# A change to a kernel

A Trainium2 kernel in Tile. Each change is traced through the code before it is run; then its result is given, and at the end why.

## The inputs

From the reference program:

~~~python
D_MODEL = 1024
BATCH = 1
SEQ = 2048
DEPTH = 1
ATTN_HEADS = 8
KV_HEADS = 2
Q_PER_KV = ATTN_HEADS // KV_HEADS
HEAD_DIM = 64
D_ATTN = ATTN_HEADS * HEAD_DIM
D_KV = KV_HEADS * HEAD_DIM
WINDOW = 128
BLOCK = 128
NUM_BUCKETS = 32
MAX_DISTANCE = 128
D_SSM = 512
SSM_GROUP = 16
N_SSM_GROUPS = D_SSM // SSM_GROUP
SSM_STATE = 64
N_DIRS = 2
N_BRANCHES = 2
EPS = 1e-6
NEG_INF = -1e30
D_IN = D_ATTN + 2 * D_KV + D_ATTN + 2 * D_SSM + N_BRANCHES * D_MODEL
SPLITS = (D_ATTN,
          D_ATTN + D_KV,
          D_ATTN + 2 * D_KV,
          2 * D_ATTN + 2 * D_KV,
          2 * D_ATTN + 2 * D_KV + D_SSM,
          2 * D_ATTN + 2 * D_KV + 2 * D_SSM)
D_MIX = D_MODEL
ATTN_HEADS_2 = 4
QK_NOPE_DIM = 128
QK_ROPE_DIM = 64
QK_HEAD_DIM = QK_NOPE_DIM + QK_ROPE_DIM
V_HEAD_DIM = 128
ATTN_WIDTH = ATTN_HEADS_2 * V_HEAD_DIM
Q_LORA_RANK = 256
KV_LORA_RANK = 128
ROPE_THETA = 10000.0
Q_BLOCK = 128
LRU_WIDTH = D_MIX - ATTN_WIDTH
LRU_HEADS = 4
CONV_WIDTH = 4
LRU_C = 8.0
def setup_inputs(seed=0):
    out = dict(first_inputs(seed))
    for name, value in second_inputs(seed + 1).items():
        if name != "x":
            out[name + "_2"] = value
    return out
def setup_inputs(seed=0):
    import zlib
    import numpy as np
    out = dict(_drawn_inputs(seed))
    spreads = {}
    factors = {'norm_gain': 5.748,
     'b_gate': 8.0,
     'attn_sink': 8.0,
     'ssm_a_re': 64.0,
     'ssm_a_im': 2.793,
     'ssm_log_dt': 2.903,
     'ssm_b_re': 3.746,
     'ssm_b_im': 3.616,
     'ssm_c_re': 3.399,
     'ssm_c_im': 3.391,
     'b_glu': 8.0,
     'norm1_g_2': 3.147,
     'q_a_norm_2': 7.001,
     'kv_a_norm_2': 4.613,
     'q_norm_2': 8.0,
     'k_norm_2': 8.0,
     'lru_ba_2': 28.549,
     'lru_bx_2': 20.953,
     'attn_out_norm_2': 11.848,
     'lru_out_norm_2': 11.089,
     'b_router_group_2': 17.292,
     'b_router_expert_2': 20.927,
     'conv_b_2': 2.756,
     'norm2_g_2': 4.729}
    for name, (base, spread) in spreads.items():
        noise = np.random.default_rng([zlib.crc32(name.encode()), seed]).standard_normal(out[name].shape)
        drawn = base * np.exp(spread * noise) if base else spread * noise
        out[name] = __import__('jax').numpy.asarray(drawn.astype(out[name].dtype))
    for name, factor in factors.items():
        out[name] = (out[name] * factor).astype(out[name].dtype)
    return out
~~~

## The kernel

This version passes the check below. Parts that the changes do not touch are left out, as marked.

~~~python
from contextlib import ExitStack
import numpy as np
import concourse.bass as bass
import concourse.bacc as bacc
import concourse.tile as tile
from concourse import mybir
from concourse.bass_utils import run_bass_kernel_spmd
F32 = mybir.dt.float32
F32R = mybir.dt.float32r
I32 = mybir.dt.int32
AF = mybir.ActivationFunctionType
OP = mybir.AluOpType
PSUM = bass.MemoryType.PSUM
DRAM = bass.MemoryType.DRAM
P = 128
S = 2048
D = 1024
NT = S // P
EPS = 1e-6
TWO_PI = 6.283185307179586
def f32(ap):
    return ap.bitcast(F32)
def dap(t, offset, ap):
    return bass.AP(tensor=t.tensor, offset=t.offset + offset, ap=ap)
class Kernel:
    def __init__(self, tc, a, out, dbg=None, stages=None):
        self.tc, self.nc, self.a, self.out, self.dbg, self.stages = tc, tc.nc, a, out, dbg or {}, stages
    def split(self, src, hi, lo, scale=None):
        nc = self.nc
        if scale is None:
            nc.scalar.copy(hi, src)
            nc.vector.tensor_tensor(lo, src, f32(hi), OP.subtract)
        else:
            nc.scalar.activation(hi, src, AF.Copy if isinstance(scale, float) else AF.Identity, scale=scale)
            nc.vector.scalar_tensor_tensor(lo, src, scale, f32(hi), op0=OP.mult, op1=OP.subtract)
    def mm3(self, ps, lh, ll, rh, rl, start, stop):
        mm = self.nc.tensor.matmul
        mm(ps, lh, rh, start=start, stop=False)
        mm(ps, lh, rl, start=False, stop=False)
        mm(ps, ll, rh, start=False, stop=stop)
    def rsqrt(self, y, v, pool, n, tag):
        nc = self.nc
        t = pool.tile([P, n], F32, name=f"rst_{tag}", bufs=2)
        nc.vector.tensor_scalar(t.bitcast(I32), v.bitcast(I32), 1, None, op0=OP.logical_shift_right)
        nc.vector.tensor_scalar(y.bitcast(I32), t.bitcast(I32), -1.0, float(0x5F3759DF), op0=OP.mult, op1=OP.add)
        for _ in range(3):
            if n == 1:
                nc.vector.scalar_tensor_tensor(t, y, v, y, op0=OP.mult, op1=OP.mult)
            else:
                nc.vector.tensor_tensor(t, y, y, OP.mult)
                nc.vector.tensor_tensor(t, t, v, OP.mult)
            nc.vector.tensor_scalar(t, t, -0.5, 1.5, op0=OP.mult, op1=OP.add)
            nc.vector.tensor_tensor(y, y, t, OP.mult)
    def build(self):
        tc, nc = self.tc, self.nc
        with ExitStack() as ctx:
            self.cst = cst = ctx.enter_context(tc.tile_pool(name="cst", bufs=1))
            self.ps = ctx.enter_context(tc.tile_pool(name="ps", bufs=1, space=PSUM))
            self.dr = ctx.enter_context(tc.tile_pool(name="dr", bufs=1, space=DRAM))
            from concourse.masks import make_identity
            self.ident = cst.tile([P, P], F32, name="ident")
            make_identity(nc, self.ident)
            self.f16 = cst.tile([P, 64], F32, name="f16")
            self.r16 = cst.tile([P, 64], F32, name="r16")
            self.qkvT = self.dram("qkvT", (768, S))
            self.u_d = self.dram("u_d", (P, 16, 512))
            self.zT = self.dram("zT", (1024, S))
            self.tgT = self.dram("tgT", (2048, S))
            self.g_d = self.dram("g_d", (32, P, 2, 17 * 16))
            self.we_d = self.dram("we_d", (32, P, 2, 2, P))
            self.k_d = self.dram("k_d", (32, 16, 496))
            self.attT = self.dram("attT", (512, S))
            self.yT = self.dram("yT", (512, S))
            self.bias_d = self.dram("bias_d", (8, P, 512))
            self.mod_d = self.dram("mod_d", (6, D))
            self.ssmT = self.dram("ssmT", (512, S))
            self.mT = self.dram("mT", (D, S))
            self.x1_d = self.dram("x1_d", (S, D))
            self.lruT = self.dram("lruT", (D, S))
            self.qnT = self.dram("qnT", (4, P, S))
            self.qrT = self.dram("qrT", (4, 64, S))
            self.knT = self.dram("knT", (4, P, S))
            self.krT = self.dram("krT", (4, 64, S))
            self.v_d = self.dram("v_d", (S, 512))
            self.mixT = self.dram("mixT", (D, S))
            self.h2_d = self.dram("h2_d", (S, D))
            self.ones = cst.tile([P, 1], F32, name="ones")
            nc.vector.memset(self.ones, 1.0)
            self.rs1 = cst.tile([P, NT], F32, name="rs1")
            for st in self.stages or ["p1", "p2a", "p2g", "p2b", "p2c", "p3", "p5", "p6", "p7", "p8"]:
# ... lines 91 to 96 stand in the diff
    def trps(self, shape=(P, 512)):
        return self.ps.tile(list(shape), F32, name="tr", tag="tr", bufs=2)
    def dram(self, name, shape):
        if name in self.dbg:
            return self.dbg[name]
        return self.dr.tile(list(shape), F32, name=name)
    def p1(self):
        tc, nc, a = self.tc, self.nc, self.a
        with ExitStack() as ctx:
            hp = ctx.enter_context(tc.tile_pool(name="hp", bufs=1))
            wp = ctx.enter_context(tc.tile_pool(name="wp", bufs=1))
            sm = ctx.enter_context(tc.tile_pool(name="sm", bufs=1))
            hh = hp.tile([P, 8, S], F32R, name="hh")
            hl = hp.tile([P, 8, S], F32R, name="hl")
            gain = sm.tile([P, 8], F32, name="gain")
            nc.sync.dma_start(gain, a["norm_gain"][0].rearrange("(k p) -> p k", p=P))
            bg = sm.tile([P, 16], F32, name="bg")
            nc.sync.dma_start(bg, a["b_gate"][0].rearrange("(k p) -> p k", p=P))
            nc.vector.tensor_scalar(bg, bg, 0.5, None, op0=OP.mult)
            x = a["x"][0]
            with tc.tile_pool(name="xp", bufs=1) as xp:
                for c in range(4):
                    xs = []
                    for i in range(4):
                        t = xp.tile([P, D], F32, name="x", bufs=6)
                        nc.sync.dma_start(t, x[(4 * c + i) * P:(4 * c + i + 1) * P, :])
                        junk = xp.tile([P, D], F32, name="junk", bufs=1)
                        v = xp.tile([P, 1], F32, name="v", bufs=4)
                        nc.scalar.activation(junk, t, AF.Square, scale=1.0 / 32.0, accum_out=v)
                        nc.vector.tensor_scalar(v, v, EPS, None, op0=OP.add)
                        r = xp.tile([P, 1], F32, name="r", bufs=4)
                        self.rsqrt(r, v, xp, 1, "x")
                        nc.vector.tensor_scalar(t, t, r, None, op0=OP.mult)
                        xs.append(t)
                    for k in range(8):
                        pt = self.trps()
                        for i in range(4):
                            nc.tensor.transpose(pt[:, i * P:(i + 1) * P], xs[i][:, k * P:(k + 1) * P], self.ident)
                        self.split(pt, hh[:, k, c * 512:(c + 1) * 512], hl[:, k, c * 512:(c + 1) * 512],
                                   scale=gain[:, k:k + 1])
            w_in = a["w_in"][0]
            def wload(c0, n):
                w = wp.tile([P, 8, n], F32, name="w", tag=f"w{n}", bufs=2)
                nc.sync.dma_start(w, w_in[:, c0:c0 + n].rearrange("(k p) n -> p k n", p=P))
                wh = wp.tile([P, 8, n], F32R, name="wh", tag=f"wh{n}", bufs=2)
                wl = wp.tile([P, 8, n], F32R, name="wl", tag=f"wl{n}", bufs=2)
                self.split(w, wh, wl)
                return wh, wl
            def coltile(c0, evac):
                wh, wl = wload(c0, P)
                for t in range(4):
                    pm = self.mmps()
                    for k in range(8):
                        self.mm3(pm, wh[:, k], wl[:, k], hh[:, k, t * 512:(t + 1) * 512],
                                 hl[:, k, t * 512:(t + 1) * 512], k == 0, k == 7)
                    evac(t, pm)
            def ev_copy(dst, r0):
                def f(t, pm):
# ... lines 155 to 157 left out
                    else:
                        nc.scalar.copy(o, pm)
# ... lines 160 to 176 left out
            with tc.tile_pool(name="up", bufs=1) as up:
# ... lines 178 to 183 left out
                for s in range(16):
# ... lines 185 to 188 left out
                    nc.scalar.copy(o, pm)
                    nc.sync.dma_start(self.u_d[:, 15 - s, :], o)
            with tc.tile_pool(name="mo", bufs=1) as mo:
                self.modulation(mo)
            with tc.tile_pool(name="cb", bufs=1) as cb:
                self.s5_tables(cb)
                with tc.tile_pool(name="cg", bufs=1) as cg:
# ... lines 196 to 204 left out
    def trig(self, pool, turns, cos, sin, tag):
# ... lines 206 to 209 left out
        nc.vector.tensor_scalar(n, turns, big, big, op0=OP.add, op1=OP.subtract)
        nc.vector.tensor_tensor(turns, turns, n, OP.subtract)
# ... lines 212 to 222 left out
    def exp_wide(self, pool, x):
# ... lines 224 to 228 left out
        nc.vector.tensor_scalar(n, n, big, None, op0=OP.subtract)
# ... lines 230 to 233 left out
        ni = pool.tile(sh, I32, name="xwi", tag="xwi", bufs=1)
        nc.vector.tensor_copy(ni, n)
        nc.vector.tensor_tensor(x, e, ni.bitcast(F32), OP.mult)
    def s5_tables(self, cb):
# ... lines 238 to 246 left out
        with tc.tile_pool(name="cb0", bufs=1) as c0:
            R = lambda n, w=64: c0.tile([64, w], F32, name=n)
            are, aim, dt = R("are"), R("aim"), R("dt", 1)
# ... lines 250 to 253 left out
            rd, tu, den = R("rd"), R("tu"), R("den")
            nc.vector.tensor_scalar(rd, are, dt, None, op0=OP.mult)
            nc.vector.tensor_scalar(tu, aim, dt, 1.0 / TWO_PI, op0=OP.mult, op1=OP.mult)
            t, em1, sn, h, cs, ct = R("t"), R("em1"), R("sn"), R("h"), R("cs"), R("ct")
# ... lines 258 to 262 left out
            nc.vector.tensor_scalar(t, tu, big, big, op0=OP.add, op1=OP.subtract)
            nc.vector.tensor_tensor(tu, tu, t, OP.subtract)
# ... lines 265 to 268 left out
            br, bi = R("br"), R("bi")
            nc.vector.tensor_tensor(br, em1, cs, OP.mult)
            nc.vector.tensor_tensor(br, br, h, OP.subtract)
# ... lines 272 to 276 left out
            cr, ci = R("cr"), R("ci")
# ... lines 278 to 283 left out
            nc.vector.tensor_tensor(ci, ci, t, OP.subtract)
# ... lines 285 to 301 left out
            nc.vector.tensor_scalar(t, self.f16, big, big, op0=OP.add, op1=OP.subtract)
            nc.vector.tensor_tensor(self.f16, self.f16, t, OP.subtract)
# ... lines 304 to 306 left out
            for d in range(2):
                sl = slice(32 * d, 32 * d + 32)
# ... lines 309 to 329 left out
                nc.vector.tensor_tensor(zs, zs, t1, OP.subtract)
# ... lines 331 to 336 left out
            for d in range(2):
                cre = a["ssm_c_re"][0, d].rearrange("g c p -> (g c) p")
                cim = a["ssm_c_im"][0, d].rearrange("g c p -> (g c) p")
                for q in range(4):
# ... lines 341 to 348 left out
                    gs = slice(32 * d + 8 * q, 32 * d + 8 * q + 8)
# ... lines 350 to 353 left out
    def s5_group_consts(self, cb, g):
# ... lines 355 to 382 left out
        nc.scalar.copy(we.rearrange("p d h n -> p (d h n)"), pt)
# ... lines 384 to 391 left out
        nc.scalar.copy(k, pk[:16, :496])
# ... lines 393 to 399 left out
    def p2a(self):
        tc, nc, a = self.tc, self.nc, self.a
        with ExitStack() as ctx:
            kp = ctx.enter_context(tc.tile_pool(name="kp", bufs=1))
            self.attn_setup(kp)
            ap = ctx.enter_context(tc.tile_pool(name="ap", bufs=1))
            sp = ctx.enter_context(tc.tile_pool(name="sp", bufs=1))
# ... lines 407 to 411 left out
    def attn_setup(self, kp):
# ... lines 413 to 416 left out
        self.KH = kp.tile([P, 2, S], F32R, name="KH")
        self.KL = kp.tile([P, 2, S], F32R, name="KL")
        with tc.tile_pool(name="as", bufs=1) as t0:
# ... lines 420 to 434 left out
            for kv in range(2):
                for c in range(2):
# ... lines 437 to 440 left out
                    sl = slice(c * 1024, (c + 1) * 1024)
# ... lines 442 to 447 left out
    def load_v(self, ap, n):
# ... lines 449 to 454 left out
        for kv in range(2):
            s = slice(kv * 64, kv * 64 + 64)
            self.split(pt[:, s], vh[:, kv, s], vl[:, kv, s])
    def attn_block(self, kp, ap, n):
# ... lines 459 to 470 left out
        for kv in range(2):
# ... lines 472 to 477 left out
            nc.vector.scalar_tensor_tensor(q[64:], q2[64:], 0.125, f32(q[64:]), op0=OP.mult, op1=OP.subtract)
# ... lines 479 to 488 left out
            ds = ap.tile([P, 4], F32, name="ds", bufs=2)
            nc.vector.tensor_tensor(ds, self.sinkb[:, kv * 4:kv * 4 + 4], m, OP.subtract)
            nc.vector.tensor_scalar(m, m, -1.0, None, op0=OP.mult)
            nc.scalar.activation(ds, ds, AF.Exp)
            for j in range(4):
                nc.scalar.activation(s[:, j, :W], s[:, j, :W], AF.Exp, bias=m[:, j:j + 1], accum_out=den[:, j:j + 1])
            nc.vector.tensor_tensor(den, den, ds, OP.add)
# ... lines 496 to 511 left out
    def s5_setup(self, sp):
# ... lines 513 to 521 left out
        self.xh = [sp.tile([P, 2, 4, 130], F32R, name=f"xh{i}") for i in range(2)]
        self.xl = [sp.tile([P, 2, 4, 130], F32R, name=f"xl{i}") for i in range(2)]
        for t in self.xh + self.xl:
# ... lines 525 to 527 left out
    def s5_batch(self, sp, b):
# ... lines 529 to 533 left out
        fv = self.f16.rearrange("p (d g) -> p d g", d=2)[:, :, G0:G0 + 4]
# ... lines 535 to 539 left out
        nc.gpsimd.tensor_tensor(ang, fv[:, :, :, None].to_broadcast(sh), self.kk[:, None, None, :].to_broadcast(sh), OP.mult)
        self.trig(sp, flat(ang), flat(cos), flat(sin), "rot")
        dec = sp.tile(sh, F32, name="dec", bufs=1)
        nc.scalar.copy(dec, rv[:, :, :, None].to_broadcast(sh))
# ... lines 544 to 550 left out
        for i in range(4):
# ... lines 552 to 554 left out
            wh = sp.tile([P, 2, 2, P], F32R, name="wh", bufs=1)
            wl = sp.tile([P, 2, 2, P], F32R, name="wl", bufs=1)
            nc.scalar.copy(wh, we)
            nc.gpsimd.tensor_tensor(wl, we, f32(wh), OP.subtract)
# ... lines 559 to 569 left out
            for d in range(2):
                for h in range(2):
                    self.mm3(pe[:, d * P:(d + 1) * P], wh[:, d, h], wl[:, d, h], uh[:, h], ul[:, h], h == 0, h == 1)
            nc.scalar.copy(E[:, :, i], pe[:, :256].rearrange("p (d k) -> p d k", d=2))
# ... lines 574 to 578 left out
        for c in range(2):
            sl = slice(c * 512, (c + 1) * 512)
# ... lines 581 to 588 left out
        for c in range(2):
            sl = slice(c * 512, (c + 1) * 512)
# ... lines 591 to 594 left out
        nc.vector.tensor_tensor(t, Z, t, OP.subtract)
        xh, xl = self.xh[b % 2], self.xl[b % 2]
        for d in range(2):
            o = 1 - d
            self.split(t[:, d], xh[:, d, :, o:o + P], xl[:, d, :, o:o + P])
        if b % 2 == 0:
            self.yb = sp.tile([P, 16, P], F32, name="yb", bufs=1)
        for i in range(4):
# ... lines 603 to 608 left out
            nc.scalar.copy(Th, T)
            nc.gpsimd.tensor_tensor(Tl, T, f32(Th), OP.subtract)
# ... lines 611 to 614 left out
            nc.scalar.copy(Gh, G)
            nc.gpsimd.tensor_tensor(Gl, G, f32(Gh), OP.subtract)
# ... lines 617 to 620 left out
            for d in range(2):
                j = 16 * (1 - d)
                self.mm3(py[:, :256], xh[:, d, i, d:d + P], xl[:, d, i, d:d + P], Gh[:, d, j:j + 256], Gl[:, d, j:j + 256], False, d == 1)
            c0 = (g % 8) * 16
            nc.scalar.copy(self.yb[:, :, c0:c0 + 16], py[:, :256].rearrange("p (t c) -> p t c", c=16))
        if b % 2 == 1:
            self.s5_out(sp, b // 2)
    def s5_out(self, sp, q):
        nc = self.nc
        for c in range(4):
# ... lines 631 to 635 left out
            nc.scalar.copy(y, pt)
# ... lines 637 to 645 left out
    def modulation(self, mo):
# ... lines 647 to 653 left out
        for q in range(6):
# ... lines 655 to 665 left out
            for h in range(2):
                sl = slice(h * 512, h * 512 + 512)
# ... lines 668 to 670 left out
            nc.sync.dma_start(self.mod_d[q:q + 1], row)
    def load_split(self, pool, src, k, n, tag, scale=None, sbufs=2):
        nc = self.nc
        wh = pool.tile([P, k, n], F32R, name=f"{tag}h")
        wl = pool.tile([P, k, n], F32R, name=f"{tag}l")
        for i in range(k):
            w = pool.tile([P, n], F32, name=f"{tag}s", bufs=sbufs)
            nc.sync.dma_start(w, src[i * P:(i + 1) * P, :])
            self.split(w, wh[:, i], wl[:, i], scale=None if scale is None else scale[:, i:i + 1])
        return wh, wl
    def p2g(self):
        tc, nc, a = self.tc, self.nc, self.a
        with tc.tile_pool(name="gp", bufs=1) as gp:
            wh, wl = self.load_split(gp, a["w_glu"][0], 4, 512, "wg")
# ... lines 685 to 687 left out
            for t in range(4):
                ts = slice(t * 512, t * 512 + 512)
# ... lines 690 to 697 left out
                for j in range(4):
                    pm = self.mmps()
                    js = slice(j * P, j * P + P)
                    for k in range(4):
                        self.mm3(pm, wh[:, k, js], wl[:, k, js], yh[:, k], yl[:, k], k == 0, k == 3)
# ... lines 703 to 707 left out
    def p2b(self):
        tc, nc, a = self.tc, self.nc, self.a
        with tc.tile_pool(name="bp", bufs=1) as bp:
            wa = self.load_split(bp, a["w_branch_attn"][0], 4, D, "wa", sbufs=1)
            ws = self.load_split(bp, a["w_branch_ssm"][0], 4, D, "ws", sbufs=1)
            for t in range(4):
                ts = slice(t * 512, t * 512 + 512)
# ... lines 715 to 723 left out
                for j in range(8):
                    js = slice(j * P, j * P + P)
                    m = []
                    for i, ((wh, wl), (hi, lo)) in enumerate(zip((wa, ws), ops)):
# ... lines 728 to 730 left out
                        for k in range(4):
                            self.mm3(pm, wh[:, k, js], wl[:, k, js], hi[:, k], lo[:, k], k == 0, k == 3)
# ... lines 733 to 736 left out
    def p2c(self):
        tc, nc, a = self.tc, self.nc, self.a
        with tc.tile_pool(name="op", bufs=1) as op:
            wh, wl = self.load_split(op, a["w_out"][0], 8, D, "wo")
            gn = op.tile([P, D], F32, name="gn")
            nc.sync.dma_start(gn, dap(a["final_norm_gain"], 0, [[0, P], [1, D]]))
            for t in range(8):
# ... lines 744 to 749 left out
                for i in range(2):
# ... lines 751 to 753 left out
                    for h in range(2):
                        hs = slice(h * 512, h * 512 + 512)
                        pm = self.mmps()
                        for k in range(8):
                            ks = slice(i * P, i * P + P)
                            self.mm3(pm, mh[:, k, ks], ml[:, k, ks], wh[:, k, hs], wl[:, k, hs], k == 0, k == 7)
# ... lines 760 to 773 left out
    def row_bcast(self, pool, src, offset, n, name):
        t = pool.tile([P, n], F32, name=name)
        self.nc.sync.dma_start(t, dap(src, offset, [[0, P], [1, n]]))
        return t
# ... lines 778 to 781 left out
    def rope_tables(self, pp):
# ... lines 783 to 785 left out
        with self.tc.tile_pool(name="rt", bufs=1) as rt:
            pi = rt.tile([P, NT], I32, name="pi")
# ... lines 788 to 790 left out
            inv = self.row_bcast(rt, a["c_inv"], 0, 32, "inv")
# ... lines 792 to 797 left out
            nc.vector.tensor_scalar(n, n, big, None, op0=OP.subtract)
# ... lines 799 to 805 left out
    def p3(self):
        tc, nc, a = self.tc, self.nc, self.a
        with ExitStack() as ctx:
            rp = ctx.enter_context(tc.tile_pool(name="rp", bufs=1))
            self.rope_tables(rp)
            pp = ctx.enter_context(tc.tile_pool(name="pp", bufs=1))
            w_in = a["w_in_2"][0]
            gain = self.col_load(pp, a["norm1_g_2"], 0, 8, "gain")
            shift = self.col_load(pp, self.mod_d, 0, 8, "shift")
            sc = self.col_load(pp, self.mod_d, D, 8, "scale")
            nc.vector.scalar_tensor_tensor(gain, sc, 1.0, gain, op0=OP.add, op1=OP.mult)
            qg = self.row_bcast(pp, a["q_norm_2"], 0, 192, "qg")
            kg = self.row_bcast(pp, a["k_norm_2"], 0, 192, "kg")
            qa = self.col_load(pp, a["q_a_norm_2"], 0, 2, "qa")
            ka = self.col_load(pp, a["kv_a_norm_2"], 0, 1, "ka")
            wh = pp.tile([P, 8, 1472], F32R, name="wh")
            wl = pp.tile([P, 8, 1472], F32R, name="wl")
            for c0, n in ((0, 448), (448, 512), (960, 512)):
                for k in range(8):
                    w = pp.tile([P, n], F32, name="ws", tag="ws", bufs=2)
                    nc.sync.dma_start(w, w_in[k * P:k * P + P, c0:c0 + n])
                    self.split(w, wh[:, k, c0:c0 + n], wl[:, k, c0:c0 + n])
            wq = self.load_split(pp, a["w_q_b_2"][0], 2, 768, "wq", scale=qa, sbufs=1)
            wkv = self.load_split(pp, a["w_kv_b_2"][0], 1, D, "wk", scale=ka, sbufs=1)
            for c in range(4):
# ... lines 831 to 839 left out
                for k in range(8):
# ... lines 841 to 845 left out
                    nc.scalar.copy(hh[:, k], v)
                    nc.gpsimd.tensor_tensor(hl[:, k], v, f32(hh[:, k]), OP.subtract)
                for i in range(4):
                    pm = self.mmps()
                    for k in range(8):
                        ks = slice(i * P, i * P + P)
                        self.mm3(pm[:, :448], hh[:, k, ks], hl[:, k, ks], wh[:, k, :448], wl[:, k, :448], k == 0, k == 7)
                    self.mla_prep(pp, 4 * c + i, pm, wq, wkv, qg, kg)
                for j in range(8):
                    pm = self.mmps()
                    js = slice(448 + j * P, 576 + j * P)
                    for k in range(8):
                        self.mm3(pm, wh[:, k, js], wl[:, k, js], hh[:, k], hl[:, k], k == 0, k == 7)
                    o = pp.tile([P, 512], F32, name="ev", bufs=2)
                    nc.scalar.copy(o, pm)
                    nc.sync.dma_start(self.lruT[j * P:j * P + P, c * 512:c * 512 + 512], o)
    def mla_prep(self, pp, n, pm, wq, wkv, qg, kg):
# ... lines 863 to 881 left out
        for h in range(2):
            p = self.mmps()
            for k in range(2):
                ks, hs = slice(k * P, k * P + P), slice(h * 384, h * 384 + 384)
                self.mm3(p[:, :384], lh[:, ks], ll[:, ks], wq[0][:, k, hs], wq[1][:, k, hs], k == 0, k == 1)
            pq.append(p)
        for h in range(2):
            p = self.ps.tile([P, 512], F32, name="aux", tag="aux", bufs=2)
            hs = slice(h * 512, h * 512 + 512)
# ... lines 891 to 907 left out
        for j in range(2):
            nc.scalar.copy(vv[:, 2 * j:2 * j + 2], pk[j].rearrange("p (o x) -> p o x", o=2)[:, :, 128:])
# ... lines 910 to 916 left out
        x1, x2 = qn[:, :, 128:160], qn[:, :, 160:192]
        k1, k2 = lat[:, 384:416], lat[:, 416:448]
        for dst, kdst, p1, p2, o2, ka, kb in ((ro[:, :4, :32], kro[:, :32], x1, x2, OP.subtract, k1, k2),
                                              (ro[:, :4, 32:], kro[:, 32:], x2, x1, OP.add, k2, k1)):
# ... lines 921 to 927 left out
        ts = slice(n * P, n * P + P)
        for i, dst in enumerate((self.qnT, self.knT, None)):
# ... lines 930 to 934 left out
            nc.scalar.copy(o, pt)
            ov = o.rearrange("p (h t) -> p h t", h=4)
            if dst is not None:
                nc.sync.dma_start(dst[:, :, ts].rearrange("h p t -> p h t"), ov)
            else:
                for half in range(2):
                    hs = slice(half * 64, half * 64 + 64)
                    nc.sync.dma_start(self.qrT.rearrange("(j o) p t -> o p j t", o=2)[half, :, :, ts], ov[hs, :2])
                    nc.sync.dma_start(self.krT.rearrange("(j o) p t -> o p j t", o=2)[half, :, :, ts], ov[hs, 2:])
    def p5(self):
        tc, nc, a = self.tc, self.nc, self.a
        with ExitStack() as ctx:
            kp = ctx.enter_context(tc.tile_pool(name="mkp", bufs=1))
            ap = ctx.enter_context(tc.tile_pool(name="map", bufs=1))
            lp = ctx.enter_context(tc.tile_pool(name="mlp", bufs=1))
# ... lines 950 to 960 left out
    def mla_head_load(self, kp, ap, h):
        nc = self.nc
        self.KN = [kp.tile([P, S], F32R, name=f"kn{i}", bufs=1) for i in "hl"]
        self.KR = [kp.tile([P, S], F32R, name=f"kr{i}", bufs=1) for i in "hl"]
        self.VV = [kp.tile([P, NT, P], F32R, name=f"vv{i}", bufs=1) for i in "hl"]
        for c in range(4):
            cs = slice(c * 512, c * 512 + 512)
# ... lines 968 to 977 left out
    def mla_chunk(self, ap, h, qc):
        nc = self.nc
        scale = 192 ** -0.5
        cs = slice(qc * 512, qc * 512 + 512)
# ... lines 982 to 990 left out
        nc.scalar.copy(qr, f)
        nc.vector.tensor_tensor(qr[64:], f[64:], f32(qr[64:]), OP.subtract)
        sc = []
        for i in range(4):
            qs = slice(i * P, i * P + P)
            s = ap.tile([P, S], F32, name="s", bufs=5)
            m = ap.tile([P, 4], F32, name="m", bufs=3)
            W = qc * 512 + (i + 1) * P
            for c in range(qc + 1):
                w = 512 if c < qc else (i + 1) * P
                ks = slice(c * 512, c * 512 + w)
                pm = self.mmps()
                self.mm3(pm[:, :w], qh[:, qs], ql[:, qs], self.KN[0][:, ks], self.KN[1][:, ks], True, False)
                nc.tensor.matmul(pm[:, :w], qr[:, qs], self.KR[0][:, ks], start=False, stop=False)
                nc.tensor.matmul(pm[:, :w], qr[:, qs], self.KR[1][:, ks], start=False, stop=True)
                mk = self.mk[:, :512] if c < qc else self.mk[:, 1024 - w:]
                nc.vector.tensor_tensor_reduce(s[:, ks], pm[:, :w], mk, 1.0, -3e38 if c == 0 else m[:, c - 1:c],
# ... lines 1008 to 1028 left out
        nc.scalar.copy(out, po)
        nc.sync.dma_start(self.mixT[h * P:h * P + P, cs], out)
    def lru_setup(self, lp):
        nc, a = self.nc, self.a
        col = lambda nm, src: self.col_load(lp, src, 0, 4, nm)
        self.cb = col("cb", a["conv_b_2"])
        self.cw = [self.col_load(lp, a["conv_w_2"], i * 512, 4, f"cw{i}") for i in range(4)]
        self.ba, self.bx = col("ba", a["lru_ba_2"]), col("bx", a["lru_bx_2"])
        for b in (self.ba, self.bx):
            nc.vector.tensor_scalar(b, b, 0.5, None, op0=OP.mult)
        lam = col("lam", a["lru_lambda_2"])
# ... lines 1040 to 1057 left out
        pi = lp.tile([P, 512], I32, name="posi")
        self.rz = lp.tile([P, S], F32, name="rz")
# ... lines 1060 to 1063 left out
        for nm, key in (("a", "lru_wa_2"), ("x", "lru_wx_2")):
            f = lp.tile([P, 4, P], F32, name="gwf", bufs=1)
            nc.sync.dma_start(f, a[key][0].rearrange("h i j -> i h j"))
            wh = lp.tile([P, 4, P], F32R, name=f"gw{nm}h")
            wl = lp.tile([P, 4, P], F32R, name=f"gw{nm}l")
            self.split(f, wh, wl)
            self.gw[nm] = wh, wl
    def lru_head(self, lp, h):
        nc = self.nc
        col = lambda x: x[:, h:h + 1]
        big = lambda nm: lp.tile([P, S], F32, name=nm, bufs=1)
        v, av, bv = big("lv"), big("la"), big("lb")
        for c in range(4):
            cs = slice(c * 512, c * 512 + 512)
# ... lines 1078 to 1085 left out
            nc.scalar.activation(xc, x[:, 3:515], AF.Identity, bias=col(self.cb), scale=col(self.cw[3]))
            for i in range(3):
                nc.vector.scalar_tensor_tensor(xc, x[:, i:i + 512], col(self.cw[i]), xc, op0=OP.mult, op1=OP.add)
            xh, xl = t("lxh", 1, F32R), t("lxl", 1, F32R)
            nc.scalar.copy(xh, xc)
            nc.gpsimd.tensor_tensor(xl, xc, f32(xh), OP.subtract)
            pa = self.mmps()
            self.mm3(pa, self.gw["a"][0][:, h], self.gw["a"][1][:, h], xh, xl, True, True)
            ra = t("ra")
            nc.scalar.activation(ra, pa, AF.Tanh, bias=col(self.ba), scale=0.5)
            px = self.mmps()
            self.mm3(px, self.gw["x"][0][:, h], self.gw["x"][1][:, h], xh, xl, True, True)
            ri = t("ri")
            nc.scalar.activation(ri, px, AF.Tanh, bias=col(self.bx), scale=0.5)
            nc.vector.tensor_scalar(ra, ra, 1.0, col(self.c4), op0=OP.add, op1=OP.mult)
# ... lines 1101 to 1114 left out
        for c in range(4):
            cs = slice(c * 512, c * 512 + 512)
# ... lines 1117 to 1126 left out
    def p6(self):
        tc, nc, a = self.tc, self.nc, self.a
        with tc.tile_pool(name="qp", bufs=1) as qp:
# ... lines 1130 to 1132 left out
            wh, wl = self.load_split(qp, a["w_out_2"][0], 8, D, "wo2", scale=gain)
            g1 = self.row_bcast(qp, self.mod_d, 2 * D, D, "g1")
            sh = self.row_bcast(qp, self.mod_d, 3 * D, D, "sh2")
            sc = self.row_bcast(qp, self.mod_d, 4 * D, D, "sc2")
            gn = self.row_bcast(qp, a["norm2_g_2"], 0, D, "gn2")
# ... lines 1138 to 1146 left out
            for t in range(8):
# ... lines 1148 to 1166 left out
                for i in range(2):
                    n = 2 * t + i
                    ks = slice(i * P, i * P + P)
                    x = qp.tile([P, D], F32, name="x1", bufs=2)
                    nc.sync.dma_start(x, self.x1_d[n * P:n * P + P, :])
                    for h in range(2):
                        hs = slice(h * 512, h * 512 + 512)
                        pm = []
                        for b in range(2):
                            p = self.mmps()
                            for k in range(4):
                                self.mm3(p, mh[:, 4 * b + k, ks], ml[:, 4 * b + k, ks], wh[:, 4 * b + k, hs], wl[:, 4 * b + k, hs], k == 0, k == 3)
# ... lines 1179 to 1193 left out
                    nc.sync.dma_start(self.h2_d[n * P:n * P + P, :], hx)
                    for k in range(0, 8, 4):
# ... lines 1196 to 1199 left out
                        self.split(pv, hT[0][:, k:k + 4, ks], hT[1][:, k:k + 4, ks])
# ... lines 1201 to 1209 left out
    def p7(self):
        tc, nc, a = self.tc, self.nc, self.a
        cst = self.cst
        NB, NC = 4, 160
        self.idx = cst.tile([P, NC], I32, name="idx")
        self.sidx = cst.tile([P, NC], I32, name="sidx")
        self.roww = cst.tile([P, NC], F32, name="roww")
        self.nbi = cst.tile([P, 32], I32, name="nbi")
        self.tli = cst.tile([P, 40], I32, name="tli")
        with tc.tile_pool(name="rp", bufs=1) as rp:
            t = lambda nm, *w, dt=F32, bufs=1: rp.tile([P, *w], dt, name=nm, bufs=bufs)
            V, G = nc.vector, nc.gpsimd
            bc = lambda ap, *sh: ap.to_broadcast([P, *sh])
            io = t("io", NC)
            G.iota(io, pattern=[[1, NC]], base=0, channel_multiplier=0, allow_small_or_imprecise_dtypes=True)
# ... lines 1225 to 1236 left out
            V.tensor_tensor(ge, z, bc(gm[:, :, None], NT, 4), OP.subtract)
# ... lines 1238 to 1258 left out
            V.tensor_tensor(us, m8[:, :, 0], m8[:, :, 1], OP.subtract)
# ... lines 1260 to 1266 left out
                V.tensor_tensor(M[:, k], bc(io[:, None, :32], NT, 32), bc(e[:, k, :, None], NT, 32), OP.is_equal)
            Ms = t("Ms", NT, 32, dt=F32R)
            V.tensor_tensor(Ms, M[:, 0], M[:, 1], OP.add)
            Mf = Ms.rearrange("p n e -> p (n e)")
            pc, pt = self.mmps(), self.mmps()
            nc.tensor.matmul(pt, on, Mf, start=True, stop=True)
            nc.tensor.matmul(pc, lo, Mf, start=True, stop=True)
            of = t("of", NT + 1, 32)
            V.memset(of[:, 0], 0.0)
            pt3 = pt.rearrange("p (n e) -> p n e", e=32)
            for n in range(NT):
                V.tensor_tensor(of[:, n + 1], of[:, n], pt3[:, n], OP.add)
            ci, nb, nf, tb = t("ci", 32, dt=I32), t("nb", 32, dt=I32), t("nf", 32), t("tb", 33)
            V.tensor_copy(ci, of[:, NT])
            V.tensor_scalar(nf, of[:, NT], 127.0, None, op0=OP.add)
            V.tensor_copy(ci, nf)
            V.tensor_scalar(nb, ci, 7, None, op0=OP.arith_shift_right)
            V.tensor_copy(self.nbi, nb)
            V.tensor_copy(nf, nb)
            V.tensor_scalar(nf, nf, float(-NB), 0.0, op0=OP.add, op1=OP.max)
            one = t("one", 32)
            V.memset(one, 1.0)
            V.memset(tb[:, 0:1], 0.0)
            V.tensor_tensor_scan(tb[:, 1:], one, nf, 0.0, op0=OP.mult, op1=OP.add)
            te, tf = t("te", 32, 32), t("tf", 33)
            V.tensor_tensor(te, bc(tb[:, None, 1:], 32, 32), bc(io[:, :32, None], 32, 32), OP.is_le)
            V.tensor_reduce(tf[:, :32], te, mybir.AxisListType.X, OP.add)
            V.tensor_copy(tf[:, 32:33], tb[:, 32:33])
            V.tensor_copy(self.tli[:, :33], tf)
            Q = t("Q", NT, 32)
            V.tensor_tensor(Q, of[:, :NT], pc.rearrange("p (n e) -> p n e", e=32), OP.add)
            V.scalar_tensor_tensor(Q, bc(tb[:, None, :32], NT, 32), 8192.0, Q, op0=OP.mult, op1=OP.add)
            V.tensor_tensor(M, M, bc(Q[:, None], 2, NT, 32), OP.mult)
            val, vi = t("val", 2, NT), t("vi", 2, NT, dt=I32)
            V.tensor_reduce(val, M, mybir.AxisListType.X, OP.add)
            V.tensor_copy(vi, val)
            ri, bi, ti = t("ri", 2, NT, dt=I32), t("bi", 2, NT, dt=I32), t("ti", 2, NT, dt=I32)
            rf, bf, tt, fl = t("rf", 2, NT), t("bf", 2, NT), t("tt", 2, NT), t("fl", 2, NT)
            V.tensor_scalar(ri, vi, 127, None, op0=OP.bitwise_and)
            V.tensor_scalar(bi, vi, 7, 63, op0=OP.arith_shift_right, op1=OP.bitwise_and)
            V.tensor_scalar(ti, vi, 13, None, op0=OP.arith_shift_right)
            V.tensor_copy(rf, ri)
            V.tensor_copy(bf, bi)
            V.tensor_copy(tt, ti)
            V.tensor_scalar(e, e, float(NB), None, op0=OP.mult)
            V.tensor_scalar(fl, bf, float(NB), None, op0=OP.is_ge)
            V.tensor_tensor(tt, tt, e, OP.subtract)
            V.scalar_tensor_tensor(tt, tt, float(32 * NB - NB), fl, op0=OP.add, op1=OP.mult)
            V.tensor_tensor(bf, bf, e, OP.add)
            V.tensor_tensor(bf, bf, tt, OP.add)
            X3 = t("X3", 3, 2, NT)
            V.tensor_copy(X3[:, 0], bc(tok[:, None], 2, NT))
            wr = t("wr", 2, NT, dt=F32R)
            V.tensor_copy(wr, w)
            V.tensor_copy(X3[:, 1], f32(wr))
            V.tensor_tensor(X3[:, 2], w, f32(wr), OP.subtract)
            pl = self.ps.tile([P, 512], F32, name="aux", tag="aux", bufs=2)
            for i in range(2 * NT):
                k, n = divmod(i, NT)
                R = rp.tile([P, P], F32R, name="R", bufs=3)
                V.tensor_scalar(R, io[:, :P], rf[:, k, n:n + 1], None, op0=OP.is_equal)
                A = rp.tile([P, 3, NC], F32R, name="A", bufs=3)
                for j in range(3):
                    V.tensor_scalar(A[:, j], io, bf[:, k, n:n + 1], X3[:, j, k, n:n + 1], op0=OP.is_equal, op1=OP.mult)
                nc.tensor.matmul(pl[:, :3 * NC], R, A.rearrange("p a b -> p (a b)"), start=i == 0, stop=i == 2 * NT - 1)
            g = t("g", NC)
            V.tensor_scalar(g, pl[:, :NC], -1.0, 0.0, op0=OP.add, op1=OP.max)
            V.tensor_copy(self.idx, g)
            pd = t("pd", 1)
            V.tensor_scalar(pd, pid, float(S + 1), None, op0=OP.add)
            V.tensor_scalar(g, pl[:, :NC], 0.0, pd, op0=OP.is_equal, op1=OP.mult)
            g2 = t("g2", NC)
            V.tensor_scalar(g2, pl[:, :NC], -1.0, None, op0=OP.add)
            V.tensor_tensor(g2, g2, g, OP.add)
            V.tensor_copy(self.sidx, g2)
            V.tensor_copy(self.roww, pl[:, NC:2 * NC])
# ... lines 1343 to 1383 stand in the diff
                dh, dl = wh[:, :8, i * 256:i * 256 + 256], wl[:, :8, i * 256:i * 256 + 256]
            else:
                nc.sync.dma_start(f.rearrange("p (k n) -> p k n", k=2), w3[i].rearrange("(k p) n -> p k n", p=P))
                fv = f.rearrange("p (k n) -> p k n", k=4)
                dh, dl = wh[:, 8:12], wl[:, 8:12]
            nc.scalar.copy(dh, fv)
            if i == 2:
                nc.gpsimd.tensor_tensor(dl, fv, f32(dh), OP.subtract)
# ... lines 1392 to 1405 stand in the diff
            pt = self.trps()
# ... lines 1407 to 1412 stand in the diff
        s = ep.tile([P, 256], F32, name="s", bufs=2)
        nc.scalar.activation(s, pm[:, :256], AF.Tanh, scale=0.5)
        nc.vector.scalar_tensor_tensor(s, s, 1.0, pm[:, :256], op0=OP.add, op1=OP.mult)
        nc.vector.tensor_tensor(s, s, pm[:, 256:], OP.mult)
        pt = self.trps()
        for j in range(2):
            nc.tensor.transpose(pt[:, j * P:(j + 1) * P], s[:, j * P:(j + 1) * P], self.ident)
        sh = ep.tile([P, 2, P], F32R, name="sh", bufs=2)
        sl = ep.tile([P, 2, P], F32R, name="sl", bufs=2)
        self.split(pt[:, :256].rearrange("p (j t) -> p j t", j=2), sh, sl, scale=0.5)
        y = ep.tile([P, D], F32, name="y", bufs=2)
        for h in range(2):
            po = self.mmps()
            for k in range(2):
                self.mm3(po, sh[:, k], sl[:, k], wh[:, 8 + 2 * k + h], wl[:, 8 + 2 * k + h], k == 0, k == 1)
            hs = slice(h * 512, h * 512 + 512)
            nc.vector.scalar_tensor_tensor(y[:, hs], po, roww, self.g2[:, hs], op0=OP.mult, op1=OP.mult)
        nc.gpsimd.indirect_dma_start(out=self.out, out_offset=bass.IndirectOffsetOnAxis(ap=sidx, axis=0),
                                     in_=y, in_offset=None, compute_op=OP.add)
def constants():
    rel = np.arange(512) - 255
    n = np.abs(rel)
    nf = np.maximum(n, 1).astype(np.float32)
    large = 8 + (np.log(nf / np.float32(8)) / np.float32(np.log(16.0)) * np.float32(8)).astype(np.int32)
    bucket = (rel > 0) * 16 + np.where(n < 8, n, np.minimum(large, 15))
    oh = (bucket[None, :] == np.arange(32)[:, None]) & (n <= 128)[None, :]
    inv = np.float32(1.0) / np.float32(10000.0) ** (np.arange(0, 64, 2, dtype=np.float32) / np.float32(64))
    return {"c_inv": inv.astype(np.float32)[None, :], "c_bucket": oh.astype(np.float32),
            "c_mask": np.where(n <= 128, 0.0, -1e30).astype(np.float32)[None, :]}
def kernel(**inputs):
    nc = bacc.Bacc("TRN2", target_bir_lowering=False, num_devices=1)
    arrays, aps = {}, {}
    for name, value in {**inputs, **constants()}.items():
        v = np.ascontiguousarray(value)
        arrays[f"in_{name}"] = v
        aps[name] = nc.dram_tensor(f"in_{name}", v.shape, mybir.dt.from_np(v.dtype), kind="ExternalInput").ap()
    out = nc.dram_tensor("out_y", (S + P, D), F32, kind="ExternalOutput").ap()
    with tile.TileContext(nc) as tc:
        Kernel(tc, aps, out).build()
    r = run_bass_kernel_spmd(nc, [arrays], core_ids=[0])
    return r.results[0]["out_y"][:S].reshape(1, S, D)
~~~

## The check

Each version is built for the chip and then run in the instruction-level simulator with its race detector on. The run must end, and the outputs must be finite and agree with the reference within bounds. A version can fail by a data race, a semaphore race, a deadlock, NaN or inf, wrong values, a read of memory that it has not written, or a refusal by the build. The simulator fills memory that was never written with NaN and refuses most reads of bytes that still belong to an earlier tile. Tile gives a tile its slot at its first write; tiles of one tag take their slots in the order in which the code first writes them, while other ready work may be reordered; a deadlock over slots is found when the kernel is built.

## Change 1, to the kernel above

~~~diff
--- before.py
+++ after.py
@@ -91,6 +91,11 @@
                 if st == "p6":
                     self.cst = ctx.enter_context(tc.tile_pool(name="cst2", bufs=1))
                     self.lg = self.cst.tile([P, NT, 36], F32, name="lg")
+                if st == "p7":
+                    self.ep = ctx.enter_context(tc.tile_pool(name="ep", bufs=1))
+                    a = self.a
+                    self.w3 = (a["w_gate_2"][0], a["w_up_2"][0], a["w_down_2"][0])
+                    self.w_next = self.expert_weights(self.ep, [w[0] for w in self.w3])
                 getattr(self, st)()
     def mmps(self, shape=(P, 512)):
         return self.ps.tile(list(shape), F32, name="mm", tag="mm", bufs=4)
@@ -1343,41 +1348,52 @@
             V.tensor_tensor(self.roww, self.roww, pl[:, 2 * NC:3 * NC], OP.add)
     def p8(self):
         tc, nc, a = self.tc, self.nc, self.a
-        ET = mybir.EngineType
-        with tc.tile_pool(name="ep", bufs=1) as ep:
-            self.g2 = self.row_bcast(ep, self.mod_d, 5 * D, D, "g2b")
-            pad = ep.tile([P, D], F32, name="pad")
-            nc.vector.memset(pad, 0.0)
-            nc.sync.dma_start(self.out[S:S + P, :], pad)
-            w3 = (a["w_gate_2"][0], a["w_up_2"][0], a["w_down_2"][0])
-            for e in range(32):
-                nb = nc.values_load(self.nbi[0:1, e:e + 1], min_val=0, max_val=16)
-                wts = self.expert_weights(ep, [w[e] for w in w3])
-                self.expert_block(ep, wts, 4 * e)
-                with tc.If(nb > 1):
-                    self.expert_block(ep, wts, 4 * e + 1)
-                    with tc.If(nb > 2):
-                        self.expert_block(ep, wts, 4 * e + 2)
-                        with tc.If(nb > 3):
-                            self.expert_block(ep, wts, 4 * e + 3)
-            nt = nc.values_load(self.tli[0:1, 32:33], min_val=0, max_val=32)
-            with tc.For_i(0, nt, 1) as i:
-                ti = ep.tile([P, 2], I32, name="ti")
-                tw = ep.tile([P, 1], F32, name="tw")
-                te = ep.tile([1, 1], I32, name="te")
-                nc.vector.tensor_copy(ti[:, 0:1], self.idx[:, bass.ds(128 + i, 1)])
-                nc.vector.tensor_copy(ti[:, 1:2], self.sidx[:, bass.ds(128 + i, 1)])
-                nc.vector.tensor_copy(tw, self.roww[:, bass.ds(128 + i, 1)])
-                nc.vector.tensor_copy(te, self.tli[0:1, bass.ds(i, 1)])
-                er = nc.sync.value_load(te[0:1, 0:1], min_val=0, max_val=31)
-                wts = self.expert_weights(ep, [w[bass.ds(er, 1)].rearrange("o k n -> (o k) n") for w in w3])
-                self.expert_block(ep, wts, None, ti[:, 0:1], ti[:, 1:2], tw)
+        ep = self.ep
+        g2 = self.row_bcast(ep, self.mod_d, 5 * D, D, "g2b")
+        self.g2 = g2
+        pad = ep.tile([P, D], F32, name="y", bufs=2)
+        nc.vector.memset(pad, 0.0)
+        nc.sync.dma_start(self.out[S:S + P, :], pad)
+        w3 = self.w3
+        wts = self.w_next
+        x0 = self.gather(ep, 0)
+        xt = self.expert_x(ep, x0)
+        for e in range(32):
+            nb = nc.values_load(self.nbi[0:1, e:e + 1], min_val=0, max_val=16)
+            x1 = self.gather(ep, 4 * e + 1)
+            xn = self.gather(ep, 4 * e + 4) if e < 31 else None
+            self.expert_mlp(ep, wts, xt, *self.row_cols(4 * e))
+            if e < 31:
+                xt = self.expert_x(ep, xn)
+                wn = self.expert_weights(ep, [w[e + 1] for w in w3])
+            with tc.If(nb > 1):
+                self.expert_mlp(ep, wts, self.expert_x(ep, x1), *self.row_cols(4 * e + 1))
+                with tc.If(nb > 2):
+                    self.expert_block(ep, wts, 4 * e + 2)
+                    with tc.If(nb > 3):
+                        self.expert_block(ep, wts, 4 * e + 3)
+            if e < 31:
+                wts = wn
+        nt = nc.values_load(self.tli[0:1, 32:33], min_val=0, max_val=32)
+        with tc.For_i(0, nt, 1) as i:
+            ti = ep.tile([P, 2], I32, name="ti")
+            tw = ep.tile([P, 1], F32, name="tw")
+            te = ep.tile([1, 1], I32, name="te")
+            nc.vector.tensor_copy(ti[:, 0:1], self.idx[:, bass.ds(128 + i, 1)])
+            nc.vector.tensor_copy(ti[:, 1:2], self.sidx[:, bass.ds(128 + i, 1)])
+            nc.vector.tensor_copy(tw, self.roww[:, bass.ds(128 + i, 1)])
+            nc.vector.tensor_copy(te, self.tli[0:1, bass.ds(i, 1)])
+            er = nc.sync.value_load(te[0:1, 0:1], min_val=0, max_val=31)
+            wts = self.expert_weights(ep, [w[bass.ds(er, 1)].rearrange("o k n -> (o k) n") for w in w3])
+            self.expert_mlp(ep, wts, self.expert_x(ep, self.gather(ep, None, ti[:, 0:1])), ti[:, 1:2], tw)
+    def row_cols(self, col):
+        return self.sidx[:, col:col + 1], self.roww[:, col:col + 1]
     def expert_weights(self, ep, w3):
         nc = self.nc
         wh = ep.tile([P, 12, 512], F32R, name="weh", bufs=2)
         wl = ep.tile([P, 12, 512], F32R, name="wel", bufs=2)
         for i in range(3):
-            f = ep.tile([P, 2048], F32, name="wf", bufs=4)
+            f = ep.tile([P, 2048], F32, name="wf", bufs=3)
             if i < 2:
                 fv = f.rearrange("p (k n) -> p k n", k=8)
                 nc.sync.dma_start(fv, w3[i].rearrange("(k p) n -> p k n", p=P))
@@ -1392,14 +1408,16 @@
             else:
                 nc.vector.tensor_tensor(dl, fv, f32(dh), OP.subtract)
         return wh, wl
-    def expert_block(self, ep, wts, col, idx=None, sidx=None, roww=None):
-        nc = self.nc
-        wh, wl = wts
-        if col is not None:
-            idx, sidx, roww = (t[:, col:col + 1] for t in (self.idx, self.sidx, self.roww))
-        x = ep.tile([P, D], F32, name="xg", bufs=2)
-        nc.gpsimd.indirect_dma_start(out=x, out_offset=None, in_=self.h2_d,
-                                     in_offset=bass.IndirectOffsetOnAxis(ap=idx, axis=0))
+    def expert_block(self, ep, wts, col):
+        self.expert_mlp(ep, wts, self.expert_x(ep, self.gather(ep, col)), *self.row_cols(col))
+    def gather(self, ep, col, idx=None):
+        x = ep.tile([P, D], F32, name="xg", bufs=3)
+        idx = self.idx[:, col:col + 1] if idx is None else idx
+        self.nc.gpsimd.indirect_dma_start(out=x, out_offset=None, in_=self.h2_d,
+                                          in_offset=bass.IndirectOffsetOnAxis(ap=idx, axis=0))
+        return x
+    def expert_x(self, ep, x):
+        nc = self.nc
         xh = ep.tile([P, 8, P], F32R, name="xh", bufs=2)
         xl = ep.tile([P, 8, P], F32R, name="xl", bufs=2)
         for k in range(0, 8, 4):
@@ -1407,6 +1425,11 @@
             for j in range(4):
                 nc.tensor.transpose(pt[:, j * P:(j + 1) * P], x[:, (k + j) * P:(k + j + 1) * P], self.ident)
             self.split(pt.rearrange("p (j t) -> p j t", j=4), xh[:, k:k + 4], xl[:, k:k + 4])
+        return xh, xl
+    def expert_mlp(self, ep, wts, xt, sidx, roww):
+        nc = self.nc
+        wh, wl = wts
+        xh, xl = xt
         pm = self.mmps()
         for k in range(8):
             self.mm3(pm, xh[:, k], xl[:, k], wh[:, k], wl[:, k], k == 0, k == 7)
~~~

### Trace

1. Hunks in order.
- `build`: before p7, opens pool `ep`, sets `self.w3`, and emits `expert_weights` for expert 0 (tags `weh`, `wel`, `wf`).
- `p8` uses `self.ep`. `pad` takes tag `y`. Gathers of blocks 4e+1 and 4e+4 move ahead. x^T and the weights of e+1 are prepared before the `If`. The loop tail uses the new helpers. `row_cols` is new.
- `wf` goes from 4 to 3 bufs.
- `expert_block` is split into `gather` (`xg`, 2 to 3 bufs), `expert_x` (`xh`, `xl`, `tr`) and `expert_mlp` (`mm`, `tr`, `s`, `sh`, `sl`, `y`).

2. Are the new names defined in time? Stages run p7 then p8. `self.ep`, `self.w3` and `self.w_next` are set at st == "p7", and `self.g2` is set before any `expert_mlp`. In `gather(ep, None, ti[:, 0:1])`, `self.idx[:, col:col + 1] if idx is None else idx` does not evaluate the slice with `None`. `xn` and `wn` exist only for e < 31 and are used only under that test. The removed `ET` has no printed user in `p8`. Closed.

3. Space in p8, per partition. `weh` and `wel`: 2 x 2 x 24576 = 98304. `wf`: 3 x 8192 = 24576. `xg`: 12288. `xh` and `xl`: 16384. `y`: 8192. `g2b`: 4096. `s`: 2048. `sh` and `sl`: 4096. The total is 169984 plus about 96 for `ti`, `tw`, `te`. The old pool had `wf` 32768, `xg` 8192 and a separate `pad` 4096, giving 178176. Phase p8 therefore shrinks.

4. Space in p7 is new, since `ep` now lies under `rp`. The constants hold 1120 (`ident`, `f16`, `r16`, `ones`, `rs1`) and 4512 (`lg`, `idx`, `sidx`, `roww`, `nbi`, `tli`), or 5632. The Trainium skill's SBUF page gives about 208 KiB usable, 212992 bytes. That leaves, after 170080 and 5632, about 37,100 for `rp`.
Printed `rp` tiles: `io` 640, `Ms` 2048, `M` 4096 (shape 2, 16, 32), `of` 2176, `ci`/`nb`/`nf`/`tb`/`one` 672, `te` 4096, `tf` 160, `Q` 2048, `val`/`vi` 256, `ri`/`bi`/`ti` 384, `rf`/`bf`/`tt`/`fl` 512, `X3` 384, `wr` 128, `R` 1536, `A` 5760, `g`/`g2` 1280, `pd` 32. The sum is 26208.
About 10,900 bytes remain for left-out lines 1225 to 1236 and 1238 to 1258. Names seen from them are `z`, `gm`, `ge`, `m8`, `us`, `e`, `w`, `tok`, `pid`, `on`, `lo`. `on` and `lo` are 512 each as 128-column operands; `z`, `ge`, `us` are at most a few hundred bytes; a [16, 32] array is 2048. Their total cannot be formed, so the sum stays open, with room for four such large arrays plus the small ones.

5. Does `cst2` gain `idx`, `sidx` and the rest after `ep` is opened above it? `s5_tables(cb)` opens `cb0` inside `cb`, and p5 opens `mkp`, `map`, `mlp` before `mla_head_load` allocates in the first of them. So a lower pool can still take tiles after an upper one is open. The question closes with `kp.tile([P, S], F32R, name=f"kn{i}", bufs=1)`, written after `map` exists.

6. Weight slots. Expert 0 takes slot 0 of `weh`/`wel` before p7. At e=0, `wn` takes slot 1, while the `If` still reads slot 0 through `wts`. At e=1, `expert_mlp` reads slot 1 and `wn` for expert 2 wants slot 0, whose last readers are in the `If` of e=0, earlier in code. At e=15 the same alternation holds: 15 in slot 1, 16 into slot 0. At e=31 no prefetch is emitted, slot 1 is current, and the loop tail takes slot 0 after expert 30's readers. Each `wf` is consumed within its own trip of `for i in range(3)`, so three slots cannot stick. No cycle.

7. `xg` slots. x0 in 0; at e=0, `x1` in 1 and `xn` in 2. x0's transposes were emitted before. `xn` is read by `expert_x(ep, xn)` before the `If`, and `x1` by the first lines inside it. The gather of 4e+2 reuses x0's slot, and that of 4e+3 has a consumed one too. At e=1 the two new gathers find every older tile's readers earlier in code. At most two unread tiles live at once, against three slots. Closed at mid loop and at e=31, where only `x1` is gathered.

8. `xh`/`xl`, two slots. Block 0 in slot 0; at e=0, block 4's in slot 1 after `expert_mlp` for block 0 is emitted. In the `If`, block 1 wants slot 0, whose reader is that mlp. Blocks 2 and 3 must each wait for their predecessor in slot 0, since slot 1 holds `xt` for the next e. Each predecessor's mlp comes first in code. At e=1 slot 1 is read and block 8 gets slot 0. Does anything need both slots while `xt` is held? `expert_block` makes one pair and consumes it, so no.

9. `x1` is written outside the `If` and read only inside it. If nb is 1 the transposes are skipped; could a later gather hit that slot with the first gather in flight? Tile's release of a tile depends on all accessors, and the writing DMA is an accessor outside the branch. The later gather is therefore ordered after the DMA itself and not only after a skipped reader. The bookkeeping across a skipped branch is not printed, so a small residue stays.

10. Are unconditional reads at 4e+1 in bounds? An absent block has `pl` = 0, and `V.tensor_scalar(g, pl[:, :NC], -1.0, 0.0, op0=OP.add, op1=OP.max)` gives index 0, a written row of `h2_d`. Column 4*30+4 = 120 and column 125 lie below 160. Nothing from the reads at 4e+1 is scattered unless nb > 1.

11. `pad` in tag `y` has the same [P, D] F32 shape and bufs=2. It is memset in full and read by `nc.sync.dma_start(self.out[S:S + P, :], pad)`. Slot reuse by a later `y` waits for that DMA. The scatters with `compute_op=OP.add` keep their code order on `self.out`, and the DMA page's warning on accumulates beside other accesses is met by completion waits that Tile draws for the same DRAM tensor.

12. PSUM: tags `mm` 4, `tr` 2, `aux` 2 are unchanged, eight banks. In `expert_mlp`, `pm` is read before `po` tiles cycle, and each group starts with `k == 0`. The GpSimd operation in `expert_weights` reads `fv` and `dh` in SBUF only.

13. Values: `expert_mlp(ep, wts, xt, *self.row_cols(4 * e))` has xt of block 4e, weights e, and columns 4e. Next, `xt` comes from the gather of 4e+4 = 4(e+1), and `wts = wn`. In the `If`, `wts` is still e. In `For_i`, gather index, `ti[:, 1:2]` and `tw` match the old arguments. The pairing holds for e = 0, 15, 31.

14. Weighing: slots, pairing and bounds close. The riskiest new access is the `x1` gather whose readers may be skipped; it closes by the release depending on every accessor. The open item is the p7 space, with about 11 KB for unseen small tiles, which probably suffices. The expected result is a pass, with a refusal for space the next likeliest.

Verdict before the run: it passes the check (chance of passing: 80 in 100).

### Result

The version deadlocked.

~~~text
DeadlockException: Deadlock detected!
Tile weh_26846 (needed by I-26850, InstTensorCopy from kernel.py::1405) is waiting for a slot of tag 'weh' (without tag= or offset=, a tile's tag is its name) of pool 'ep' (bufs=2); all of that tag's slots are held by weh_25975, weh_26511.
Tile wf_27183 (needed by I-27184, InstDMACopy from kernel.py::1399) is waiting for a slot of tag 'wf' (without tag= or offset=, a tile's tag is its name) of pool 'ep' (bufs=3); all of that tag's slots are held by wf_26848, wf_26852, wf_26856.
Tile xh_26526 (needed by I-26525, BassTileConditionalBlock from kernel.py::1369) is waiting for a slot of tag 'xh' (without tag= or offset=, a tile's tag is its name) of pool 'ep' (bufs=2); only 1 of that tag's slots is held (by xh_26495), but this control-flow block can't start until as many are free as its body uses.
If the tiles on a line above must be live at the same time, raise bufs= for their tag or give some of them another tag.
  line 1473, in kernel: with tile.TileContext(nc) as tc:
~~~

## Trying a fix

The third line of the message is the root. At e=0 `xt = self.expert_x(ep, xn)` takes one `xh` slot (xh_26495) before `tc.If(nb > 1)`, and its reader is the `expert_mlp` of e=1, after the `If`. The `If` body writes three `xh` tiles, blocks 4e+1 to 4e+3, so it counts both slots and cannot start with one free. That `expert_mlp` needs `mm` tiles, which come behind those of the `If`, so xh_26495 stays held. weh_26846 then waits for weh_25975, read inside the `If`, and wf_27183 for casts that need weh_26846. `xl` has the same fault. The pair held across the `If` needs tags that its body does not use. Raising bufs to 3 could let three body tiles claim all three, and costs 8192 bytes.

~~~diff
--- before.py
+++ after.py
@@ -1358,5 +1358,5 @@
         wts = self.w_next
         x0 = self.gather(ep, 0)
-        xt = self.expert_x(ep, x0)
+        xt = self.expert_x(ep, x0, "xn")
         for e in range(32):
             nb = nc.values_load(self.nbi[0:1, e:e + 1], min_val=0, max_val=16)
@@ -1365,5 +1365,5 @@
             self.expert_mlp(ep, wts, xt, *self.row_cols(4 * e))
             if e < 31:
-                xt = self.expert_x(ep, xn)
+                xt = self.expert_x(ep, xn, "xn")
                 wn = self.expert_weights(ep, [w[e + 1] for w in w3])
             with tc.If(nb > 1):
@@ -1417,8 +1417,8 @@
                                           in_offset=bass.IndirectOffsetOnAxis(ap=idx, axis=0))
         return x
-    def expert_x(self, ep, x):
-        nc = self.nc
-        xh = ep.tile([P, 8, P], F32R, name="xh", bufs=2)
-        xl = ep.tile([P, 8, P], F32R, name="xl", bufs=2)
+    def expert_x(self, ep, x, tag="x"):
+        nc = self.nc
+        xh = ep.tile([P, 8, P], F32R, name=f"{tag}h", bufs=1)
+        xl = ep.tile([P, 8, P], F32R, name=f"{tag}l", bufs=1)
         for k in range(0, 8, 4):
             pt = self.trps()
~~~

The body now needs one `xh` and one `xl`, which nothing outside holds at the `If`. The prefetched pair has one slot per tag, whose last reader, the `expert_mlp` of 4e, comes earlier in code. Four single slots total 16384 bytes, as before. For `xg`, `x1` holds one of three and the body makes two, so it just fits. A pass is expected. Chance of passing: 80 in 100.

The patched version passed the check.

The pass confirms that two single-slot tag pairs end the deadlock, and that `ep` fits beside p7's tiles. It does not show that the cut to `bufs=1` was needed, or that three slots would have failed. The patched version was not run on a chip. The patch cures the fault. It gives up rotation: `expert_x(ep, xn, "xn")` must wait for the matmuls of block 4e, and the block's and loop tail's pairs have one slot each.

## Why change 1 failed

The rule that decides the case is in the message, which says of `xh` that this control-flow block can't start until as many slots are free as its body uses; a slot that a tile used in the body already holds, as `x1` does for `xg`, need not be free. Before the change, each `expert_block` made its `xh` and `xl` and read them itself, so no pair made before `tc.If(nb > 1)` waited for a reader after it. The body could have both slots.

On a chip. The build stops while the instructions are being ordered, so no program exists and nothing reaches a chip.

The trace in hindsight. Step 8 went wrong. It asked the right question, "Does anything need both slots while `xt` is held?", and answered "`expert_block` makes one pair and consumes it, so no". It took the block's tiles one at a time, as straight-line code, and never added the slots claimed at the block's start to the one held by `xt`.

Step 6's "No cycle" fell with it, since releasing expert 0's `weh` slot depends on that block running. Its claim that three `wf` slots "cannot stick" is also false: each `wf` needs a `weh` slot to be copied into, and the message shows all three held. Three slots are nevertheless enough once the block can start, as the patched version keeps them and passes.

Step 7 used the same one-at-a-time reasoning for `xg`. There the sum does fit: `x1` and the body's two gathers make three.

Step 10 has a slip: 4*30+4 is 124, not 120, which still lies below 160, so its conclusion stands. Step 14 said that the slots close, which is false. It named space as the likeliest failure and gave the block's slots no weight; the patched version, whose `ep` has the same byte total, built.

To carry over. When a tile is made before a control-flow block such as `tc.If` and read only after it, count that tile together with all slots of its tag that the block's body uses, because the held tile's slot is not free when the block is to start. If the sum exceeds `bufs`, give the held tile and the body's tiles different tags, or raise `bufs` until the sum fits.
